# A change to a kernel

A Trainium2 kernel in raw Bass. Each change is traced through the code before it is run; then its result is given, and at the end why.

## The inputs

From the reference program:

~~~python
D_MODEL = 1024
BATCH = 1
SEQ = 512
DEPTH = 4
N_MIXERS = 3
N_A_LAYERS = (DEPTH + 2) // 3
N_B_LAYERS = (DEPTH + 1) // 3
N_C_LAYERS = DEPTH // 3
NORM_EPS = 1e-6
NEG_BIG = -1e30
LB_FLOOR = 1e-30
A_WIDTH = D_MODEL
A_HEAD_DIM = 128
A_HEADS = A_WIDTH // A_HEAD_DIM
A_CHUNK = 64
B_HEAD_DIM = 64
B_HEADS = D_MODEL // B_HEAD_DIM
B_WIDTH = B_HEADS * B_HEAD_DIM
DILATED_GROUPS = ((128, 1), (512, 4), (2048, 16))
B_N_GROUPS = len(DILATED_GROUPS)
ALIBI_MAX_EXP = 8.0
C_WIDTH = D_MODEL
C_CHUNK = 128
C_GROUPS = 8
C_GROUP_DIM = C_WIDTH // C_GROUPS
kernel_name = 'hybrid_hgrn2_dilated_gmlp'
_drawn_inputs = setup_inputs
def setup_inputs(seed: int = 0) -> dict:
    key = jax.random.key(seed)
    ks = jax.random.split(key, 16)
    nrm = jax.random.normal
    f32 = jnp.float32
    return {
        'x': nrm(ks[0], (BATCH, SEQ, D_MODEL), f32),
        'norm_w': 1.0 + 0.02 * nrm(ks[1], (DEPTH, D_MODEL), f32),
        'a_w_in': nrm(ks[2], (N_A_LAYERS, D_MODEL, 4 * A_WIDTH), f32) * D_MODEL ** -0.5,
        'a_lower_bounds': 0.1 * nrm(ks[3], (N_A_LAYERS, A_WIDTH), f32),
        'a_o_norm_w': 1.0 + 0.02 * nrm(ks[4], (N_A_LAYERS, A_HEAD_DIM), f32),
        'a_w_out': nrm(ks[5], (N_A_LAYERS, A_WIDTH, D_MODEL), f32) * A_WIDTH ** -0.5,
        'b_w_in': nrm(ks[6], (N_B_LAYERS, D_MODEL, (3 * B_N_GROUPS + 1) * B_WIDTH), f32) * D_MODEL ** -0.5,
        'b_q_norm_w': 1.0 + 0.02 * nrm(ks[7], (N_B_LAYERS, B_N_GROUPS, B_HEAD_DIM), f32),
        'b_k_norm_w': 1.0 + 0.02 * nrm(ks[8], (N_B_LAYERS, B_N_GROUPS, B_HEAD_DIM), f32),
        'b_w_out': nrm(ks[9], (N_B_LAYERS, B_WIDTH, D_MODEL), f32) * B_WIDTH ** -0.5,
        'c_w_in': nrm(ks[10], (N_C_LAYERS, D_MODEL, 3 * C_WIDTH), f32) * D_MODEL ** -0.5,
        'c_v_norm_w': 1.0 + 0.02 * nrm(ks[11], (N_C_LAYERS, C_WIDTH), f32),
        'c_v_norm_b': 0.02 * nrm(ks[12], (N_C_LAYERS, C_WIDTH), f32),
        'c_w_s': nrm(ks[13], (N_C_LAYERS, C_GROUPS, C_CHUNK, C_CHUNK), f32) * C_CHUNK ** -0.5,
        'c_b_s': 1.0 + 0.1 * nrm(ks[14], (N_C_LAYERS, C_GROUPS, C_CHUNK), f32),
        'c_w_out': nrm(ks[15], (N_C_LAYERS, C_WIDTH, D_MODEL), f32) * C_WIDTH ** -0.5,
    }
def setup_inputs(seed=0):
    import zlib
    import numpy as np
    out = dict(_drawn_inputs(seed))
    spreads = {}
    factors = {'a_lower_bounds': 8.0,
     'a_o_norm_w': 3.845,
     'b_q_norm_w': 8.0,
     'b_k_norm_w': 8.0,
     'c_v_norm_w': 8.0,
     'c_v_norm_b': 8.0}
    for name, (base, spread) in spreads.items():
        noise = np.random.default_rng([zlib.crc32(name.encode()), seed]).standard_normal(out[name].shape)
        drawn = base * np.exp(spread * noise) if base else spread * noise
        out[name] = __import__('jax').numpy.asarray(drawn.astype(out[name].dtype))
    for name, factor in factors.items():
        out[name] = (out[name] * factor).astype(out[name].dtype)
    return out
~~~

## The kernel

This version passes the check below. Parts that the changes do not touch are left out, as marked.

~~~python
from contextlib import ExitStack
import numpy as np
import concourse.bass as bass
from concourse import mybir
F32 = mybir.dt.float32
F32R = mybir.dt.float32r
U8 = mybir.dt.uint8
ALU = mybir.AluOpType
ACT = mybir.ActivationFunctionType
AX = mybir.AxisListType.X
P = 128
D = 1024
S = 512
KT = D // P
TT = S // P
HEADS = D // P
# ... lines 17 to 21 left out
A_PARTS = (1, 0, 2, 3)
B_PARTS = (0, 1, 3, 4, 2, 5, 8, 6, 7, 9)
B_RING = (0, 1, 4, 5, 2, 6, 7, 4, 5, 3)
A_CHUNKS, B_CHUNKS, OUT_CHUNKS = len(A_PARTS), len(B_PARTS), 8
# ... lines 26 to 31 left out
LEVELS = 7
QUADS = (2, 8, 32)
WINDOW = 32
WINDOWS = P // WINDOW
VISIT_ENDS = (WINDOWS, 2 * WINDOWS, 3 * WINDOWS, 4 * WINDOWS)
BLOCKS_OF = (((0, 0), (1, 0)), ((2, 0), (3, 0)), ((0, 1), (1, 1), (2, 1)), ((3, 1), (0, 2), (1, 2), (2, 2), (3, 2)))
# ... lines 38 to 47 stand in the diff
DIL = (1, 4, 16)
B_UNITS = 8
B_BANKS = B_UNITS + 2
V0_BANK, GATE_BANK = 4, 9
UNIT_BANK = (0, 1, 2, 3, 5, 6, 7, 8)
# ... lines 53 to 61 left out
LAYER_IN = (HEADS * A_CHUNKS, HEADS * B_CHUNKS, C_V_CHUNKS + C_UG_CHUNKS, HEADS * A_CHUNKS)
IN0 = [sum(LAYER_IN[:n]) + OUT_CHUNKS * n for n in range(4)]
# ... lines 64 to 77 left out
    last = C_V_CHUNKS + C_UG_CHUNKS - 2
# ... lines 79 to 82 left out
    ident = np.eye(P, dtype=np.float32)
# ... lines 84 to 89 left out
    at = 3 * WINDOW // 2
    for m in QUADS[:-1]:
        for blocks, back in (((1, 2, 3), 1), ((2, 3), 2), ((3,), 3)):
# ... lines 93 to 96 left out
    before = np.where(j >= i, j - i - P, MASKED)
# ... lines 98 to 106 left out
def build(nc, x, norm_w, a_w_in, a_lower_bounds, a_o_norm_w, a_w_out, b_w_in, b_q_norm_w, b_k_norm_w,
# ... lines 108 to 114 left out
    with ctx:
# ... lines 116 to 125 left out
        ident = sb("ident", [P, P])
# ... lines 127 to 135 left out
        def carve(start, *shape):
            n = int(np.prod(shape))
            assert start + n <= SCRATCH
            v = scratch[:, start:start + n]
            if len(shape) == 2:
                v = v.rearrange("p (a b) -> p a b", a=shape[0])
            if len(shape) == 3:
                v = v.rearrange("p (a b c) -> p a b c", a=shape[0], b=shape[1])
            return v, start + n
        zeros, ones_row = scratch[:, 0:P], scratch[0:1, P:2 * P]
# ... lines 146 to 152 stand in the diff
        a_gate, at = carve(at, 2, S)
# ... lines 154 to 160 stand in the diff
        a_ss, at = carve(at, 3, TT)
# ... lines 162 to 167 stand in the diff
        b_v0, at = carve(at, TT, P)
        b_sg, at = carve(at, S)
        b_g, at = carve(at, 2, S)
        b_lse, _ = carve(at, 2, S)
        b_s0, at = carve(at, 2, 2, 256)
        b_wt, _ = carve(at, 2, S)
        b_s1, at = carve(at, 2, 2, 256)
        b_s = (b_s0, b_s1)
        b_w, b_t = b_wt[:, 0], b_wt[:, 1]
        b_pt, at = carve(at, 2, S)
        b_p = (b_pt, b_qk[:, 0:2], b_pt, b_qk[:, 0:2])
        b_raw, at = carve(at, 3 * TT, 256)
        b_v, at = carve(at, 2, 2 * TT, P)
        b_vf, at = carve(at, S)
        b_sq, at = carve(at, S)
        b_dist, at = carve(at, 4 * P)
        b_d = b_lse[:, 0]
        b_ss, at = carve(at, 3 * TT * 4)
        b_rs, at = carve(at, 3 * TT * 4)
        b_m, at = carve(at, 4 * B_SLOTS)
        b_l, at = carve(at, 4 * B_SLOTS)
        b_rl, at = carve(at, 4 * B_SLOTS)
        b_lnl, at = carve(at, 4 * B_SLOTS)
        slope = sb("slope", [P, 48])
        at = 0
        c_v, at = carve(at, TT, D)
        c_base, at = carve(at, HEADS, P)
        c_ones, at = carve(at, P)
        c_ws, at = carve(at, HEADS, P)
        c_wt, at = carve(at, HEADS, P)
        c_bs, at = carve(at, HEADS, P)
        c_sp, at = carve(at, S)
        c_x2, at = carve(at, 2, S)
        c_z, at = carve(at, 2, S)
        c_u, at = carve(at, 2, S)
        c_g, at = carve(at, 2, S)
        c_st, at = carve(at, TT, 12)
        c_mv, at = carve(at, TT, 4)
        causal, at = carve(at, P)
        ps = [ctx.enter_context(nc.psum_tensor(f"ps{n}", [P, S], F32)) for n in (0, 1)]
        scores2 = ctx.enter_context(nc.psum_tensor("scores2", [P, 2 * S], F32))
        ps += [scores2[:, 0:S], scores2[:, S:2 * S]]
        ps += [ctx.enter_context(nc.psum_tensor(f"ps{n}", [P, S], F32)) for n in range(4, 8)]
        acc = ps[0:2]
        score = ps[2:4]
# ... lines 213 to 218 left out
        s_mask = sem("s_mask")
# ... lines 220 to 259 left out
        qk_done = sem("qk_done")
# ... lines 261 to 264 left out
        g_ready = sem("g_ready")
        sd_done = sem("sd_done")
        sd_spread = sem("sd_spread")
        kT_ready = sem("kT_ready")
# ... lines 269 to 271 left out
        keys_moved = sem("keys_moved")
        queries_moved = sem("queries_moved")
        far_done = sem("far_done")
        t_step = sem("t_step")
        rs_done = sem("rs_done")
        o_ready = sem("o_ready")
# ... lines 278 to 344 left out
        def static(v):
            return isinstance(v, int)
# ... lines 347 to 361 left out
        def h_banks(n, t):
            if t == 1:
                return score
# ... lines 365 to 370 stand in the diff
            return bank[:, k * 2 * P:(k + 1) * 2 * P]
        def by_token(tokens):
            return tokens.rearrange("p (a r) -> p r a", r=DIL[1])
        def by_residue(bank):
            return bank[:].rearrange("p (r a) -> p r a", r=DIL[1])
# ... lines 376 to 449 left out
        def _(pool):
            pool.dma_start(ident[:], c_ident).then_inc(s_ident, 16)
# ... lines 452 to 460 left out
            pool.dma_start(a_mask[:], c_masks).then_inc(s_mask, 16)
# ... lines 462 to 486 stand in the diff
                    layer_a(n // 3)
        @block.tensor
        def _(pe):
            def feature_step(bank, ring, k, tokens=slice(0, S)):
# ... lines 491 to 615 left out
            def layer_a(n, idx):
                H0 = HEADS * idx
                def body(j, par, proj, mix, end):
# ... lines 619 to 621 left out
                    later = not static(h) or h > H0
# ... lines 623 to 630 left out
                    def own_and_pairs():
                        pe.wait_ge(qk_done, h + 1)
                        if later:
                            pe.wait_ge(st_step, h * 3)
                        for at, wide in ((0, S), (S, S // 2)):
                            products = a_qk[:, at:at + wide].rearrange("p (t w c) -> p w t c", t=TT, w=WINDOWS)
                            for w in range(WINDOWS):
                                to = score[0][w * WINDOW:(w + 1) * WINDOW, at // 4:(at + wide) // 4]
                                last = nc.tensor.matmul(to, a_ones, products[:, w], start=True, stop=True)
                                if at:
# ... lines 641 to 674 stand in the diff
                        pe.wait_ge(keys_moved, h * LEVELS + LEVELS)
                        if later:
# ... lines 677 to 683 stand in the diff
                        pe.wait_ge(vT_done, h + 1)
                        pe.wait_ge(sd_done, h * KEPT + KEPT)
                        for t in range(TT - 1):
                            last = nc.tensor.matmul(score[0][:, t * P:(t + 1) * P], a_kt[:, t], a_vt[:, t],
                                                    start=True, stop=True)
                        last.then_inc(kv_ready, 1)
                    def values():
                        pe.wait_ge(sd_spread, h * SPREAD + SPREAD)
                        pe.wait_ge(st_step, h * 3 + 3)
                        if later:
                            pe.wait_ge(on_done, h)
                        for t in range(TT):
# ... lines 696 to 702 stand in the diff
                        pe.wait_ge(on_done, h)
# ... lines 704 to 708 left out
                    def bank_free(c):
                        first = static(i) and i == 0
                        if c == 0 and not first:
                            pe.wait_ge(v_act, i + H0)
# ... lines 713 to 718 left out
                    last_proj = static(i) and i == HEADS - 1
# ... lines 720 to 737 left out
                    def last_tile(*ks):
                        for k in ks:
                            if k == 0:
                                pe.wait_ge(sd_spread, h * SPREAD + SPREAD)
                            wide(n, k, (3,))
                    def second_tile(*ks):
                        for k in ks:
                            if k == 0:
                                pe.wait_ge(gate_done, h + 1)
                            wide(n, k, (1,))
# ... lines 748 to 766 stand in the diff
                        turn_k()
# ... lines 768 to 776 left out
                        return
# ... lines 778 to 786 stand in the diff
                    if last_proj:
                        for k in range(3):
                            steps[24 + k] = [lambda k=k: gate_bank(k)]
                    if end:
# ... lines 791 to 1053 left out
        def _(act):
# ... lines 1055 to 1130 left out
            def split_y(n, k):
                act.wait_ge(y_done, KT * n + k + 1)
                nc.scalar.activation(op_hi[:, k], y[:, k], ACT.Copy).then_inc(y_hi, 1)
# ... lines 1134 to 1138 left out
            def layer_a(n, idx):
                H0, A0, per = HEADS * idx, ACC0[n], len(A_PARTS)
                def body(j, par, proj, mix, end):
# ... lines 1142 to 1155 left out
                    if mix:
                        act.wait_ge(vT_ready, h + 1)
                        if later:
                            act.wait_ge(o_ready, h)
                        nc.scalar.activation(a_vt, turn[0][:].rearrange("p (t c) -> p t c", t=TT),
                                             ACT.Copy).then_inc(vT_done, 1)
                    def root(of):
                        act.wait_ge(oms_done, of + 1)
                        if not static(of) or of > 0:
                            act.wait_ge(rs_done, of)
                        nc.scalar.activation(a_ss[:, 1], a_ss[:, 0], ACT.Sqrt, scale=1.0 / P,
# ... lines 1167 to 1183 stand in the diff
                        last.then_inc(sd_spread, 1)
                    last_proj = static(i) and i == HEADS - 1
                    if mix and not proj:
# ... lines 1187 to 1196 stand in the diff
                                act.wait_ge(out_ready, OUT_UNITS * n)
                        else:
                            act.wait_ge(acc_ready, i * 4 + A0)
                        ring = a_last_ring if static(i) and i == HEADS - 1 else a_ring
                        split_chunks(IN0[n], per, j, par, (2, 3), ring)
                        act.wait_ge(acc_ready, i * 4 + (A0 + 1))
                        if not (static(i) and i < 2):
                            act.wait_ge(g_ready, i * G_STEPS + G_STEPS * (H0 - 1))
                        if not (static(i) and i + H0 == 0):
                            act.wait_ge(kf_done, i + H0)
                        nc.scalar.activation(a_t[:, par, 0:S], acc[0][:], ACT.Sigmoid)
                        nc.scalar.activation(a_sig[:, 2], acc[0][:], ACT.Sigmoid, scale=-1.0).then_inc(f_act, 1)
# ... lines 1209 to 1221 stand in the diff
                            split_chunks(IN0[n], per, j if par == 0 else j + 1, 1 - par, (0, 1), a_ring)
                    if mix:
                        act.wait_ge(kT_ready, h + 1)
                        if later:
# ... lines 1226 to 1335 left out
                    def gate():
                        act.wait_ge(acc_ready, i * B_BANKS + (B0 + B_BANKS))
                        if not (static(i) and i < 2):
                            act.wait_ge(bg_done, i - 1)
                        nc.scalar.activation(by_token(b_g[:, par]), by_residue(acc[1]), ACT.Copy).then_inc(bgate_done, 1)
# ... lines 1341 to 1497 left out
        def _(dve):
# ... lines 1499 to 1502 left out
            def split_lo_chunk(n0, per, j, par, c, rings):
                split_lo(landed(n0, per, j, par, c)[0], rings(par, c), chunk(n0, per, j, par, c))
            def split_lo_out(n, c):
                split_lo((OUT0[n] + c) % RAW, OUT_RING[c], OUT0[n] + c)
# ... lines 1507 to 1545 left out
            def split_y(n, k):
                dve.wait_ge(y_hi, KT * n + k + 1)
                nc.vector.tensor_tensor(op_lo[:, k], y[:, k], op_hi[:, k].bitcast(F32),
                                        ALU.subtract).then_inc(y_lo, 1)
# ... lines 1550 to 1607 left out
            def layer_a(n, idx):
                H0 = HEADS * idx
# ... lines 1610 to 1613 left out
                def body(j, par, proj, mix, end):
                    i = j * 2 + par
# ... lines 1616 to 1621 stand in the diff
                    def forget():
                        dve.wait_ge(f_act, i + (H0 + 1))
                        one_minus, floor = bound[:, 1, idx, bass.ds(i, 1)], bound[:, 0, idx, bass.ds(i, 1)]
                        nc.vector.tensor_scalar(a_t[:, par, 0:S], a_t[:, par, 0:S], one_minus, floor, ALU.mult, ALU.add)
                        nc.vector.tensor_scalar(a_k[:, par], a_sig[:, 2], one_minus, None, ALU.mult).then_inc(kf_done, 1)
                        dve.wait_ge(kf_done, i + (H0 + 1))
                    def decays(which):
                        for s in which:
                            size = S >> s
                            at = 2 * S - 2 * size
                            pairs = a_t[:, par, at:at + size].rearrange("p (b u) -> p b u", u=2)
                            nc.vector.tensor_tensor(a_t[:, par, at + size:at + size + size // 2],
                                                    pairs[:, :, 0], pairs[:, :, 1], ALU.mult).then_inc(t_step, 1)
                            dve.wait_ge(t_step, i * LEVELS + (LEVELS * H0 + s + 1))
                    def query():
                        dve.wait_ge(q_act, i + (H0 + 1))
                        nc.vector.tensor_tensor(a_q[:, par], acc[1][:], a_sig[:, 0], ALU.mult).then_inc(q_done, 1)
                    def products():
                        q, k = a_q[:, par], a_k[:, par]
                        dve.wait_ge(q_done, i + (H0 + 1))
                        nc.vector.tensor_tensor(a_qk[:, 0:S], q, k, ALU.mult)
                        nc.vector.tensor_tensor(q, q, a_t[:, par, 0:S], ALU.mult).then_inc(qf_done, 1)
                    def pair_products():
                        q, k = a_q[:, par], a_k[:, par]
                        dve.wait_ge(qf_done, i + (H0 + 1))
                        nc.vector.tensor_tensor(a_qk[:, S:], q.rearrange("p (b u) -> p b u", u=2)[:, :, 1],
                                                k.rearrange("p (b u) -> p b u", u=2)[:, :, 0],
# ... lines 1649 to 1694 stand in the diff
                        nc.vector.copy_predicated(a_sw, mask, of).then_inc(sd_done, 1)
                    def keep_pairs():
                        to = a_sw.rearrange("p t (b u) -> p t b u", u=2)[:, :, :, 1]
                        mask = a_mask[:, WINDOW:3 * WINDOW // 2].unsqueeze(1).to_broadcast([P, TT, WINDOW // 2])
                        of = score[0][:, P:3 * P // 2].rearrange("p (t b) -> p t b", t=TT)
                        nc.vector.copy_predicated(to, mask, of).then_inc(sd_done, 1)
                    def keep_quad(r, back):
# ... lines 1702 to 1709 stand in the diff
                        nc.vector.copy_predicated(to, mask.unsqueeze(1).to_broadcast([P, TT, nb, wide]),
                                                  of).then_inc(sd_done, 1)
                    def carry():
                        dve.wait_ge(kv_ready, h + 1)
                        if later:
                            dve.wait_ge(o_ready, h)
                        nc.vector.tensor_copy(a_st[:, 0], score[0][:, 0:P]).then_inc(st_step, 1)
                        for t in (1, 2):
                            dve.wait_ge(st_step, h * 3 + t)
                            decay = a_t[:, prev, 2 * S - 8 + t:2 * S - 7 + t]
# ... lines 1720 to 1722 left out
                    def o_squares(of):
                        dve.wait_ge(sq_done, of + 1)
                        nc.vector.tensor_reduce(a_ss[:, 0], a_sq, AX, ALU.add).then_inc(oms_done, 1)
                    def o_norm(of):
                        dve.wait_ge(oroot_done, of + 1)
                        nc.vector.reciprocal(a_ss[:, 2], a_ss[:, 1]).then_inc(rs_done, 1)
                        dve.wait_ge(rs_done, of + 1)
                        if not static(of) or of > H0:
                            dve.wait_ge(oT_ready, of)
                        nc.vector.tensor_tensor(a_on, obank[:].rearrange("p (t c) -> p t c", t=TT),
                                                a_ss[:, 2].unsqueeze(2).to_broadcast([P, TT, P]),
                                                ALU.mult).then_inc(on_done, 1)
                    def into_y():
                        dve.wait_ge(oT_ready, h)
                        nc.vector.scalar_tensor_tensor(y[:, i - 2], turn[1][:], vec[:, 16 + idx:17 + idx],
# ... lines 1738 to 1848 stand in the diff
                dve.wait_ge(s_dist, 16)
                def body(j, par, proj, mix, end):
                    i = j * 2 + par
                    h = i - 1
                    prev = 1 - par
                    later = not static(h) or h > 0
                    def unit(u):
                        bank = acc[UNIT_BANK[u] % 2]
# ... lines 1857 to 1956 left out
                    def gate():
                        dve.wait_ge(sg_done, h + 1)
                        nc.vector.tensor_tensor(b_sg, b_sg, b_g[:, prev], ALU.mult).then_inc(bg_done, 1)
                    def into_y():
                        dve.wait_ge(mg_sub, h + 1)
                        dve.wait_ge(w_sig, h + 1)
                        nc.vector.tensor_tensor(b_d, b_d, b_w, ALU.mult).then_inc(mg_mul, 1)
                        dve.wait_ge(mg_mul, h + 1)
                        nc.vector.tensor_tensor(b_d, b_d, b_t, ALU.add).then_inc(mg_add, 1)
                        dve.wait_ge(mg_add, h + 1)
                        dve.wait_ge(bg_done, h + 1)
                        nc.vector.tensor_tensor(y[:, h], b_d, b_sg, ALU.mult).then_inc(y_done, 1)
# ... lines 1969 to 2168 left out
~~~

## The check

Each version is built for the chip and then run in the instruction-level simulator with its race detector on. The run must end, and the outputs must be finite and agree with the reference within bounds. A version can fail by a data race, a semaphore race, a deadlock, NaN or inf, wrong values, a read of memory that it has not written, or a refusal by the build. The simulator fills memory that was never written with NaN and refuses most reads of bytes that still belong to an earlier tile. The race detector takes semaphore waits and drains, with what follows from them, as order. Queue order serves between TensorE's matmuls and transposes, except in the row-tile case below; on another engine it does not order a compute instruction's write after an earlier compute instruction's read, whatever the distance. It also counts as data races, when nothing orders them, two engines on one PSUM bank and 32-partition quadrant, reads included; two matmuls from different row tiles of one tiling mode into one bank and quadrant; and two Pool instructions in which different Q7 cores both read or both write the same 16 partitions, the cores being counted from each operand's start partition. A wait on an engine's compute instruction covers its earlier compute instructions. Most reads of SBUF or PSUM bytes last written under another tensor's name are refused, padding included.

## Change 1, to the kernel above

~~~diff
--- before.py
+++ after.py
@@ -38,10 +38,12 @@
 BLOCK_ORDER = ((0, 0), (1, 0), (2, 0), (3, 0), (2, 1), (3, 1), (3, 2), (0, 1), (1, 1), (2, 2), (3, 3), (3, 4))
 G_STEPS = VISIT_ENDS[-1]
 KEPT = 2 + 3 * (len(QUADS) - 1)
+MOVES = 5
 SPREAD = 2
 QUAD_MASK = 3 * WINDOW // 2
+QUAD_AT = ((1, 0), (0, 192), (1, 192))
 MASKS = WINDOW + WINDOW // 2 + QUAD_MASK * (len(QUADS) - 1)
-SCRATCH = 15024
+SCRATCH = 15664
 SMALL_CONSTANTS = 10
 GELU_SCALE = 2 * (2 / np.pi) ** 0.5
 MASKED = -3e38
@@ -146,7 +148,7 @@
         at = 0
         a_qq, at = carve(at, 6, S)
         a_qq = a_qq.rearrange("p (h x) s -> p h x s", h=2)
-        a_q, a_far, a_farthest = a_qq[:, :, 0], a_qq[:, :, 1], a_qq[:, :, 2]
+        a_q, a_k12 = a_qq[:, :, 0], a_qq[:, :, 2]
         a_k, at = carve(at, 2, S)
         a_t, at = carve(at, 2, 2 * S)
         a_v, at = carve(at, 2, S)
@@ -154,7 +156,6 @@
         a_sig, at = carve(at, 3, S)
         a_vt, at = carve(at, TT, P)
         a_sd, at = carve(at, TT, P)
-        a_kt, at = carve(at, 3, P)
         a_st, at = carve(at, 3, P)
         a_sq, at = carve(at, TT, P)
         a_on, at = carve(at, TT, P)
@@ -162,6 +163,9 @@
         a_qk, at = carve(at, S + S // 2)
         a_sw, at = carve(at, TT, WINDOW)
         a_ones, at = carve(at, WINDOW)
+        a_q1, at = carve(at, 2, S)
+        a_q2, at = carve(at, 3, S)
+        a_kt = a_q2[:, 1, 0:3 * P].rearrange("p (t c) -> p t c", t=3)
         a_mask = sb("a_mask", [P, MASKS], U8)
         at = 0
         b_qk, at = carve(at, 6, S)
@@ -365,6 +369,13 @@
             if t == 2:
                 return (obank, spare)
             return turn
+        def q_level(r, side):
+            return (a_qq[:, side], a_q1, a_q2)[r]
+        def k_level(r, side):
+            return (a_k[:, side], a_k12[:, 0], a_k12[:, 1])[r]
+        def totals(side, m, u):
+            start = 2 * S - 2 * S // m
+            return a_t[:, side, start:start + S // m].rearrange("p (b u) -> p b u", u=u)
         def keys_from(u):
             return P if u == 0 else 0
         def slot_half(bank, k):
@@ -462,25 +473,41 @@
             def layer_a(idx):
                 H0 = HEADS * idx
                 def body(j, par, proj, mix, end):
-                    h = j * 2 + par + (H0 - 1)
-                    prev = 1 - par
-                    def move_keys(n):
+                    head = j * 2 + par + H0
+                    def move_keys(n, k):
                         m = 1 << n
                         nb = S // (2 * m)
-                        start = 2 * S - 2 * S // m
-                        decay = a_t[:, prev, start:start + 2 * nb].rearrange("p (b u) -> p b u", u=2)[:, :, 1]
-                        k = a_k[:, prev].rearrange("p (b u m) -> p b u m", u=2, m=m)[:, :, 0, :]
-                        if n:
-                            pool.wait_ge(keys_moved, h * LEVELS + n)
-                        nc.gpsimd.tensor_tensor(k, k, decay.unsqueeze(2).to_broadcast([P, nb, m]),
+                        k = k.rearrange("p (b u m) -> p b u m", u=2, m=m)[:, :, 0, :]
+                        nc.gpsimd.tensor_tensor(k, k, totals(par, m, 2)[:, :, 1].unsqueeze(2).to_broadcast([P, nb, m]),
                                                 ALU.mult).then_inc(keys_moved, 1)
-                    if mix:
-                        pool.wait_ge(qk_done, h + 1)
-                        move_keys(0)
-                        for r in range(len(QUADS)):
-                            pool.wait_ge(g_ready, h * G_STEPS + VISIT_ENDS[1 + r])
-                            move_keys(2 * r + 1)
-                            move_keys(2 * r + 2)
+                    def next_keys(r):
+                        m = QUADS[r]
+                        nb = S // (4 * m)
+                        pool.wait_ge(keys_moved, head * LEVELS + 2 * r + 1)
+                        k, to = (k_level(x, par).rearrange("p (b u m) -> p b u m", u=4, m=m) for x in (r, r + 1))
+                        near = totals(par, m, 4).rearrange("p b (v u) -> p b v u", u=2)[:, :, :, 1]
+                        far = totals(par, 2 * m, 2)[:, :, 1].unsqueeze(2).to_broadcast([P, nb, m])
+                        nc.gpsimd.tensor_tensor(to[:, :, 3], k[:, :, 3],
+                                                a_ones[:, 0:m].unsqueeze(1).to_broadcast([P, nb, m]), ALU.mult)
+                        nc.gpsimd.tensor_tensor(to[:, :, 1], k[:, :, 1], far, ALU.mult)
+                        nc.gpsimd.tensor_tensor(to[:, :, 2], k[:, :, 2],
+                                                near[:, :, 1].unsqueeze(2).to_broadcast([P, nb, m]), ALU.mult)
+                        nc.gpsimd.tensor_tensor(to[:, :, 0], k[:, :, 0],
+                                                near[:, :, 0].unsqueeze(2).to_broadcast([P, nb, m]),
+                                                ALU.mult).then_inc(keys_moved, 1)
+                        pool.wait_ge(keys_moved, head * LEVELS + 2 * r + 2)
+                        nc.gpsimd.tensor_tensor(to[:, :, 0], to[:, :, 0], far, ALU.mult).then_inc(keys_moved, 1)
+                    if proj:
+                        pool.wait_ge(qk_done, head + 1)
+                        move_keys(0, a_k[:, par])
+                        next_keys(0)
+                        if head:
+                            pool.wait_ge(kT_ready, head)
+                        next_keys(1)
+                        pool.wait_ge(g_ready, head * G_STEPS + VISIT_ENDS[3])
+                        for n in (5, 6):
+                            pool.wait_ge(keys_moved, head * LEVELS + n)
+                            move_keys(n, k_level(2, par))
                 iterations(body)
             for n in range(layers):
                 if n % 3 == 0:
@@ -641,34 +668,33 @@
                                     last.then_inc(g_ready, 1)
                     def quad_scores(r):
                         m = QUADS[r]
-                        bank = score[(r + 1) % 2]
                         pe.wait_ge(far_done, h * 6 + 2 * r + 2)
                         pe.wait_ge(keys_moved, h * LEVELS + 2 * r + 1)
                         if r == 0 and later:
                             pe.wait_ge(sd_spread, h * SPREAD)
-                        if r:
-                            pe.wait_ge(sd_done, h * KEPT + (2, 5)[r - 1])
+                        queries, of_keys = q_level(r, prev), k_level(r, prev)
                         if m == WINDOW:
-                            ends = [0] * WINDOWS
+                            ends = [QUAD_AT[r][1]] * WINDOWS
                             for group, n in BLOCK_ORDER:
                                 t, w = BLOCKS_OF[group][n]
                                 keys = slice(t * P + w * m, t * P + (w + 1) * m)
                                 start, wide = ends[group], (3 - w) * m
                                 ends[group] += wide
-                                last = nc.tensor.matmul(bank[group * m:(group + 1) * m, start:start + wide],
-                                                        a_k[:, prev, keys],
-                                                        a_qq[:, prev, 0:3 - w, keys.start + m:keys.stop + m],
+                                last = nc.tensor.matmul(score[1][group * m:(group + 1) * m, start:start + wide],
+                                                        of_keys[:, keys],
+                                                        queries[:, 0:3 - w, keys.start + m:keys.stop + m],
                                                         start=True, stop=True)
                                 if n + 1 == len(BLOCKS_OF[group]):
                                     last.then_inc(g_ready, 1)
                             return
+                        bank, at = score[QUAD_AT[r][0]], QUAD_AT[r][1]
                         for t in range(TT):
                             for w in range(WINDOWS):
                                 rows = slice(w * WINDOW, (w + 1) * WINDOW)
                                 keys = slice(t * P + w * WINDOW, t * P + (w + 1) * WINDOW)
-                                of = a_qq[:, prev, 0:2, keys].rearrange("p x (h c) -> p x h c", c=4 * m)[:, :, :, m:]
-                                to = bank[rows, t * 48:t * 48 + 48]
-                                last = nc.tensor.matmul(to, a_k[:, prev, keys], of, start=True, stop=True)
+                                of = queries[:, 0:2, keys].rearrange("p x (h c) -> p x h c", c=4 * m)[:, :, :, m:]
+                                to = bank[rows, at + t * 48:at + t * 48 + 48]
+                                last = nc.tensor.matmul(to, of_keys[:, keys], of, start=True, stop=True)
                                 if t == TT - 1:
                                     last.then_inc(g_ready, 1)
                     def turn_k():
@@ -677,7 +703,7 @@
                             pe.wait_ge(kT_done, h)
                         for t in range(TT - 1):
                             last = nc.tensor.transpose(spare[:, t * P:(t + 1) * P],
-                                                       a_k[:, prev, t * P:(t + 1) * P], ident[:])
+                                                       k_level(2, prev)[:, t * P:(t + 1) * P], ident[:])
                         last.then_inc(kT_ready, 1)
                     def states():
                         pe.wait_ge(kT_done, h + 1)
@@ -696,7 +722,7 @@
                             to = obank[:, t * P:(t + 1) * P]
                             last = nc.tensor.matmul(to, a_sd[:, t], a_vt[:, t], start=True, stop=(t == 0))
                             if t:
-                                last = nc.tensor.matmul(to, a_q[:, prev, t * P:(t + 1) * P], a_st[:, t - 1],
+                                last = nc.tensor.matmul(to, a_q2[:, 0, t * P:(t + 1) * P], a_st[:, t - 1],
                                                         start=False, stop=True)
                         last.then_inc(o_ready, 1)
                     def turn_o():
@@ -748,19 +774,20 @@
                     def second_half(*ks):
                         for k in ks:
                             wide(n, k, (2, 3))
+                    def scores():
+                        own_and_pairs()
+                        for r in range(len(QUADS)):
+                            quad_scores(r)
                     if mix and not proj:
-                        own_and_pairs()
-                        quad_scores(0)
+                        scores()
                         turn_v()
                         gate_bank(3, 4, 5, 6, 7)
-                        quad_scores(1)
                         first_tile(0, 1)
                         second_tile(0, 1)
                         first_tile(2)
                         second_tile(2)
                         first_tile(3)
                         second_tile(3)
-                        quad_scores(2)
                         first_tile(4)
                         second_tile(4)
                         first_tile(5)
@@ -778,9 +805,7 @@
                     steps = {}
                     if mix:
                         steps[1] = [turn_v]
-                        for r, at in ((0, 4), (1, 11), (2, 17)):
-                            steps[at] = [lambda r=r: quad_scores(r)]
-                        steps[4].insert(0, own_and_pairs)
+                        steps[6] = [scores]
                         steps[21] = [turn_k]
                         steps[23] = [states]
                         steps[27] = [values]
@@ -1167,17 +1192,18 @@
                                              bias=eps[:]).then_inc(oroot_done, 1)
                     def spread_windows():
                         act.wait_ge(sd_done, h * KEPT + KEPT)
-                        if later:
-                            act.wait_ge(o_ready, h)
                         for w in range(WINDOWS):
                             of = slice(w * WINDOW, (w + 1) * WINDOW)
                             last = nc.scalar.activation(a_sd[of, :, of], a_sw[of], ACT.Copy)
                         last.then_inc(sd_spread, 1)
                     def keep_blocks():
                         act.wait_ge(g_ready, h * G_STEPS + G_STEPS)
+                        if later:
+                            act.wait_ge(o_ready, h)
                         for group, tiles, w, at in ((0, slice(0, 2), 0, 0), (1, slice(2, 4), 0, 0), (2, slice(0, 3), 1, 0),
                                                     (3, slice(3, 4), 1, 0), (3, slice(0, 4), 2, 64)):
                             wide, count = (3 - w) * WINDOW, tiles.stop - tiles.start
+                            at += QUAD_AT[-1][1]
                             of = score[1][group * WINDOW:(group + 1) * WINDOW, at:at + count * wide]
                             last = nc.scalar.activation(a_sd[w * WINDOW:(w + 1) * WINDOW, tiles, (w + 1) * WINDOW:],
                                                         of.rearrange("p (t c) -> p t c", t=count), ACT.Copy)
@@ -1187,10 +1213,10 @@
                         freed_y(0, 1, 2)
                         gate_sigmoid()
                         freed_y(3, 4, 5)
+                        keep_blocks()
                         root(h - 1)
                         split_out(n, (4,))
                         spread_windows()
-                        keep_blocks()
                     if proj:
                         if static(i) and i == 0:
                             if n:
@@ -1209,13 +1235,12 @@
                         if last_proj:
                             split_out(n, (0,))
                         if mix:
+                            keep_blocks()
                             spread_windows()
                         act.wait_ge(acc_ready, i * 4 + (A0 + 2))
                         if not (static(i) and i + H0 == 0):
                             act.wait_ge(q_done, i + H0)
                         nc.scalar.activation(a_sig[:, 0], acc[1][:], ACT.Sigmoid).then_inc(q_act, 1)
-                        if mix:
-                            keep_blocks()
                         if last_proj:
                             split_out(n, (1,))
                         else:
@@ -1616,6 +1641,7 @@
                     h = i + (H0 - 1)
                     prev = 1 - par
                     later = not static(h) or h > H0
+                    head = i + H0
                     def gate():
                         dve.wait_ge(g_act, h + 1)
                         nc.vector.tensor_tensor(a_gate[:, prev], acc[1][:], a_sig[:, 1], ALU.mult).then_inc(gate_done, 1)
@@ -1649,46 +1675,52 @@
                                                 ALU.mult).then_inc(qk_done, 1)
                     def taken(g):
                         dve.wait_ge(g_ready, h * G_STEPS + VISIT_ENDS[g])
-                    def move_queries(n):
+                    def kept(count):
+                        dve.wait_ge(sd_done, h * KEPT + count)
+                    def move_queries(n, q, of, side, before):
                         m = 1 << n
                         nb = S // (2 * m)
-                        start = 2 * S - 2 * S // m
-                        decay = a_t[:, prev, start:start + 2 * nb].rearrange("p (b u) -> p b u", u=2)[:, :, 0]
-                        q = a_q[:, prev].rearrange("p (b u m) -> p b u m", u=2, m=m)[:, :, 1, :]
-                        nc.vector.tensor_tensor(q, q, decay.unsqueeze(2).to_broadcast([P, nb, m]),
+                        if before:
+                            dve.wait_ge(queries_moved, of * MOVES + before)
+                        q = q.rearrange("p (b u m) -> p b u m", u=2, m=m)[:, :, 1, :]
+                        nc.vector.tensor_tensor(q, q, totals(side, m, 2)[:, :, 0].unsqueeze(2).to_broadcast([P, nb, m]),
                                                 ALU.mult).then_inc(queries_moved, 1)
-                    def moved(n):
-                        dve.wait_ge(queries_moved, h * LEVELS + n)
-                    def kept(count):
-                        dve.wait_ge(sd_done, h * KEPT + count)
                     def far_queries(r):
                         m = QUADS[r]
                         nb = S // (4 * m)
-                        start = 2 * S - 2 * S // m
-                        decay = a_t[:, prev, start:start + 4 * nb].rearrange("p (b u) -> p b u", u=4)
-                        q = a_q[:, prev].rearrange("p (b u m) -> p b u m", u=4, m=m)
-                        far = a_far[:, prev].rearrange("p (b u m) -> p b u m", u=4, m=m)
-                        moved(2 * r + 1)
-                        to = slice(2, 4) if m < WINDOW else slice(1, 3)
-                        nc.vector.tensor_tensor(far[:, :, to], q[:, :, 2:4],
-                                                decay[:, :, 1:3].unsqueeze(3).to_broadcast([P, nb, 2, m]),
+                        dve.wait_ge(queries_moved, head * MOVES + r + 1)
+                        q, far = (q_level(r, par)[:, x].rearrange("p (b u m) -> p b u m", u=4, m=m) for x in range(2))
+                        nc.vector.tensor_tensor(far[:, :, 1:3], q[:, :, 2:4],
+                                                totals(par, m, 4)[:, :, 1:3].unsqueeze(3).to_broadcast([P, nb, 2, m]),
                                                 ALU.mult).then_inc(far_done, 1)
                     def farthest_queries(r):
                         m = QUADS[r]
                         nb = S // (4 * m)
-                        start = 2 * S - 2 * S // m
-                        decay = a_t[:, prev, start:start + 4 * nb].rearrange("p (b u) -> p b u", u=4)
-                        far = a_far[:, prev].rearrange("p (b u m) -> p b u m", u=4, m=m)
-                        dve.wait_ge(far_done, h * 6 + 2 * r + 1)
-                        to, of = far[:, :, 1], far[:, :, 3]
+                        far = q_level(r, par)[:, 1].rearrange("p (b u m) -> p b u m", u=4, m=m)
+                        dve.wait_ge(far_done, head * 6 + 2 * r + 1)
+                        to = far[:, :, 3]
                         if m == WINDOW:
-                            to, of = a_farthest[:, prev].rearrange("p (b u m) -> p b u m", u=4, m=m)[:, :, 1], far[:, :, 2]
-                        nc.vector.tensor_tensor(to, of,
-                                                decay[:, :, 1].unsqueeze(2).to_broadcast([P, nb, m]),
+                            to = a_q2[:, 2].rearrange("p (b u m) -> p b u m", u=4, m=m)[:, :, 1]
+                        nc.vector.tensor_tensor(to, far[:, :, 2],
+                                                totals(par, m, 4)[:, :, 1].unsqueeze(2).to_broadcast([P, nb, m]),
                                                 ALU.mult).then_inc(far_done, 1)
+                    def next_queries(r):
+                        m = QUADS[r]
+                        nb = S // (4 * m)
+                        q, far = (q_level(r, par)[:, x].rearrange("p (b u m) -> p b u m", u=4, m=m) for x in range(2))
+                        to = q_level(r + 1, par)[:, 0].rearrange("p (b u m) -> p b u m", u=4, m=m)
+                        first = totals(par, m, 4)[:, :, 0]
+                        if r == 1 and head:
+                            dve.wait_ge(o_ready, head)
+                        nc.vector.tensor_copy(to[:, :, 0], q[:, :, 0])
+                        nc.vector.tensor_tensor(to[:, :, 1], q[:, :, 1], first.unsqueeze(2).to_broadcast([P, nb, m]), ALU.mult)
+                        dve.wait_ge(far_done, head * 6 + 2 * r + 2)
+                        nc.vector.tensor_tensor(to[:, :, 2:4], far[:, :, 1:4:2],
+                                                first.unsqueeze(2).unsqueeze(3).to_broadcast([P, nb, 2, m]),
+                                                ALU.mult).then_inc(queries_moved, 1)
                     def spread_before():
                         if later:
-                            dve.wait_ge(sd_spread, h * SPREAD - 1)
+                            dve.wait_ge(sd_spread, h * SPREAD)
                     def keep_own():
                         mask = a_mask[:, 0:WINDOW].unsqueeze(1).to_broadcast([P, TT, WINDOW])
                         of = score[0][:, 0:P].rearrange("p (t c) -> p t c", t=TT)
@@ -1702,8 +1734,9 @@
                         m = QUADS[r]
                         nb = WINDOW // (4 * m)
                         to = a_sw.rearrange("p t (b c) -> p t b c", c=4 * m)[:, :, :, back * m:]
-                        of = score[(r + 1) % 2][:, 0:192].rearrange("p (t x b c) -> p t x b c", t=TT, x=2, b=nb)
-                        of = (of[:, :, 0], of[:, :, 1, :, m:], of[:, :, 1, :, 0:m])[back - 1]
+                        of = score[QUAD_AT[r][0]][:, QUAD_AT[r][1]:QUAD_AT[r][1] + 192]
+                        of = of.rearrange("p (t x b c) -> p t x b c", t=TT, x=2, b=nb)
+                        of = (of[:, :, 0], of[:, :, 1, :, 0:2 * m], of[:, :, 1, :, 2 * m:])[back - 1]
                         at = 3 * WINDOW // 2 + QUAD_MASK * r + (0, 24, 40)[back - 1]
                         wide = 4 * m - back * m
                         mask = a_mask[:, at:at + nb * wide].rearrange("p (b c) -> p b c", b=nb)
@@ -1738,111 +1771,104 @@
                                                        a_gate[:, par], ALU.mult, ALU.mult).then_inc(y_done, 1)
                     last_proj = static(i) and i == HEADS - 1
                     ring = a_last_ring if last_proj else a_ring
-                    if mix:
-                        move_queries(0)
-                        if static(h) and h == 0:
-                            dve.wait_ge(s_mask, 16)
-                        far_queries(0)
-                        farthest_queries(0)
-                        if proj:
-                            gate()
-                        else:
-                            split_lo_out(n, 2)
-                    if proj:
-                        split_lo_chunk(IN0[n], len(A_PARTS), j, par, 2, ring)
-                    if end and not (mix and not proj):
+                    def keep(*which):
+                        for n in which:
+                            if n:
+                                kept(n)
+                            if n == 0:
+                                keep_own()
+                            elif n == 1:
+                                keep_pairs()
+                            else:
+                                keep_quad((n - 2) // 3, (n - 2) % 3 + 1)
+                    if mix and not proj:
+                        split_lo_out(n, 2)
+                        split_lo_out(n, 3)
+                        split_y(n, 0)
+                        split_y(n, 1)
+                        spread_before()
+                        taken(1)
+                        keep(0)
+                        split_y(n, 2)
+                        keep(1, 2, 3, 4)
+                        gate()
+                        split_y(n, 3)
+                        taken(2)
+                        keep(5)
+                        taken(3)
+                        move_queries(5, a_q2[:, 0], h, prev, 3)
+                        keep(6)
+                        move_queries(6, a_q2[:, 0], h, prev, 4)
+                        keep(7)
+                        o_squares(h - 1)
+                        split_y(n, 4)
+                        split_y(n, 5)
+                        o_norm(h - 1)
                         into_y()
-                    for r in range(len(QUADS)):
-                        if mix and r == 0:
-                            spread_before()
-                            taken(1)
-                            move_queries(1)
-                            keep_own()
-                            kept(1)
-                            moved(2)
-                            move_queries(2)
-                            keep_pairs()
-                            kept(2)
-                            far_queries(1)
-                            if proj:
-                                keep_quad(0, 1)
-                                kept(3)
-                            farthest_queries(1)
-                            if not proj:
-                                split_lo_out(n, 3)
-                                split_y(n, 0)
-                                keep_quad(0, 1)
-                                kept(3)
-                                split_y(n, 1)
-                            keep_quad(0, 2)
-                            kept(4)
-                            if not proj:
-                                gate()
-                            else:
-                                split_lo_chunk(IN0[n], len(A_PARTS), j, par, 3, ring)
-                            keep_quad(0, 3)
-                        elif mix:
-                            taken(1 + r)
-                            if r + 1 < len(QUADS):
-                                kept(2 + 3 * r)
-                            move_queries(2 * r + 1)
-                            if r + 1 < len(QUADS):
-                                keep_quad(r, 1)
-                                kept(3 + 3 * r)
-                            moved(2 * r + 2)
-                            move_queries(2 * r + 2)
-                            if r + 1 < len(QUADS):
-                                keep_quad(r, 2)
-                                kept(4 + 3 * r)
-                                far_queries(r + 1)
-                                keep_quad(r, 3)
-                                farthest_queries(r + 1)
-                            elif proj:
-                                query()
-                            else:
-                                o_norm(h - 1)
-                        if proj:
-                            if r == 0:
-                                if not mix:
-                                    split_lo_chunk(IN0[n], len(A_PARTS), j, par, 3, ring)
-                                if last_proj:
-                                    split_lo_out(n, 0)
-                            if r == 1:
-                                forget()
-                                decays((0, 1, 2))
-                            if r == 2:
-                                if not mix:
-                                    query()
-                                decays((3, 4))
-                        if mix and not proj:
-                            if r == 0:
-                                split_y(n, 2)
-                                split_y(n, 3)
-                            if r == 1:
-                                o_squares(h - 1)
-                                split_y(n, 4)
-                                split_y(n, 5)
-                            if r == 2:
-                                into_y()
-                    if proj:
-                        products()
-                        decays((5, 6))
-                    if proj:
-                        pair_products()
-                    if mix:
                         carry()
-                    if mix and not proj:
                         split_y(n, 6)
                         for c in (4, 5, 6):
                             split_lo_out(n, c)
+                        o_squares(h)
+                        o_norm(h)
+                        return
+                    if mix:
+                        gate()
+                    if proj:
+                        split_lo_chunk(IN0[n], len(A_PARTS), j, par, 2, ring)
+                    if end:
+                        into_y()
+                    if not proj:
+                        return
+                    if mix:
+                        if static(h) and h == 0:
+                            dve.wait_ge(s_mask, 16)
+                        spread_before()
+                        taken(1)
+                        keep(0)
+                    split_lo_chunk(IN0[n], len(A_PARTS), j, par, 3, ring)
+                    if mix:
+                        keep(1)
+                    if last_proj:
+                        split_lo_out(n, 0)
+                    forget()
+                    for level in range(3):
+                        if mix:
+                            keep(2 + level)
+                        decays((level,))
+                    if mix:
+                        taken(2)
+                        keep(5)
+                        taken(3)
+                        move_queries(5, a_q2[:, 0], h, prev, 3)
+                        keep(6)
+                        move_queries(6, a_q2[:, 0], h, prev, 4)
+                        keep(7)
+                    query()
+                    decays((3, 4))
+                    products()
+                    decays((5, 6))
+                    pair_products()
+                    if mix:
+                        carry()
                     if last_proj:
                         split_lo_out(n, 1)
-                    elif proj:
+                    else:
                         for c in (0, 1):
                             split_lo_chunk(IN0[n], len(A_PARTS), j if par == 0 else j + 1, 1 - par, c, a_ring)
+                    move_queries(0, a_q[:, par], head, par, 0)
+                    far_queries(0)
+                    farthest_queries(0)
                     if mix and not last_proj:
                         o_squares(h)
+                    next_queries(0)
+                    if mix and not last_proj:
                         o_norm(h)
+                    for r in range(1, len(QUADS)):
+                        far_queries(r)
+                        farthest_queries(r)
+                        if r == 1:
+                            next_queries(1)
                 iterations(body)
             def layer_b(n):
                 B0 = ACC0[n]
~~~

### Trace

1. Hunks.
- Constants: `MOVES = 5`, `QUAD_AT`, `SCRATCH` +640.
- Carve: `a_k12` replaces `a_far`/`a_farthest`; new `a_q1`, `a_q2`; `a_kt` aliases `a_q2[:, 1, 0:384]`.
- Helpers `q_level`, `k_level`, `totals`.
- Pool: key moves run at `proj` for `head`, out of place through `next_keys`; `keys_moved`, `qk_done`, `kT_ready`, `g_ready`.
- PE `quad_scores`: banks and offsets from `QUAD_AT`; the `sd_done` wait is removed.
- `turn_k` reads `k_level(2, prev)`; `values` reads `a_q2[:, 0]`; `scores` at step 6.
- ACT: the `o_ready` wait moves to `keep_blocks`, which now precedes `spread_windows`.
- DVE: new move, far and next functions, `keep`, new body order.

2. Space. The A carve loses 384 floats and gains 2·512 + 3·512 = 2560, net +2176. `SCRATCH` grows by 640 floats (2560 bytes). Printed A sizes: `a_qq` 3072, `a_k` 1024, `a_t` 2048, `a_v` 1024, `a_gate` 1024, `a_sig` 1536, `a_vt` 512, `a_sd` 512, `a_st` 384, `a_sq` 512, `a_on` 512, `a_ss` 12, `a_qk` 768, `a_sw` 128, `a_ones` 32, `a_q1` 1024, `a_q2` 1536. The sum is 15660 ≤ 15664, so the `carve` assert holds. The SBUF total cannot be formed from the printed lines.

3. Layout. `a_qq[:, side]` has three slots. Slot 0 is q, slot 1 is far at level 0, and slot 2 is `a_k12[:, side]`. So level-1 keys live in `a_qq[:, 0, 2]` and level-2 keys in `a_qq[:, 1, 2]`, single-buffered for all heads. `a_q1` and `a_q2` are single-buffered too. Each reuse across heads needs its own order.

4. Counts per head. `keys_moved`: move 0 gives 1, `next_keys(0)` 2 and 3, `next_keys(1)` 4 and 5, moves 5 and 6 give 6 and 7, equal to `LEVELS`. PE waits for 1, 3, 5 and, in `turn_k`, 7. `queries_moved`: move 0, next 0, next 1, moves 5 and 6 make 5 = `MOVES`; the waits `head*5 + r + 1` and `before` 3 and 4 fit. `far_done` gives 6, `g_ready` 4·4 = 16, `sd_done` 8 = `KEPT`, `sd_spread` 2. With `spread_windows` now second, `spread_before` waiting `h*2` covers the previous head's reads of `a_sw`.

5. PSUM columns. Is the removed `sd_done` wait needed? `score[0]`: own 0:128, pairs 128:192, r=1 192:384. `score[1]`: r=0 0:192, r=2 from 192; group 3 takes 64 + 4·32 = 192, ending at 384, inside 512. The columns are disjoint, but the check counts bank and quadrant.
- `keep(0)`, `keep(1)` read `score[0]` after `taken(1)`, which is `g_ready ≥ h*16 + VISIT_ENDS[1] = h*16 + 8`.
- Increments for h=0: own and pairs 1..4, `quad_scores(0)` 5..8, `quad_scores(1)` 9..12, `quad_scores(2)` 13..16.
- So `taken(1)` covers PE through r=0 only.

6. Does `quad_scores(1)` overlap those reads? It writes `score[QUAD_AT[1][0]]` = `score[0]`, `bank[rows, 192 + t*48 : ...]`, on all four quadrants. Its waits are `far_done ≥ h*6 + 4` and `keys_moved ≥ h*7 + 3`. Both are produced in the previous iteration, where this head was projected, before the DVE reaches `keep(0)`. The removed `pe.wait_ge(sd_done, h * KEPT + (2, 5)[r - 1])` was the line that put `keep_own` and `keep_pairs` before this write. `scores()` issues r=1 directly after r=0.
- On the DVE side, i=1, h=0: `gate`, `split_lo_chunk(…2…)`, `s_mask`, `spread_before` (no wait, `later` false), `taken(1)`, `keep_own` reading `score[0][:, 0:P]` on 128 partitions.
- `gate` waits `g_act` for the gate bank of the previous projection, and the chunk split waits on ACT's split. Neither follows PE step 6 of this iteration through a printed line.
- No wait orders the PE writes to `score[0]` at 192:384 against the DVE read of `score[0]` at 0:128. The Trainium skill's page "PSUM — Partial Sum Buffer" states that two engines on one bank and quadrant collide even at disjoint columns. This is a race on the first mixed head.

7. Is step 6's reading of the increments certain? The line under `if at:` in `own_and_pairs` is `last.then_inc(g_ready, 1)`, once per window, four in all. The r<2 path increments at `t == TT - 1`, four; the r=2 path once per group, four. The total matches `G_STEPS = 16`, so 8 is the end of r=0.

8. Same question on `score[1]`. `keep(2..4)` are `keep_quad(0, ·)` reading `score[1][:, 0:192]` with only `kept(n)` and the earlier `taken(1)`. `quad_scores(2)` writes `score[1]` from 192, waiting on `far_done` and `keys_moved` alone. In the `proj` path `forget()` stands before `keep(2)` and waits `f_act`, which follows `acc_ready ≥ i*4 + A0 + 1`; if that bank completes after step 6, PE order covers these reads. The step numbering is left out. In the last iteration (`mix and not proj`) `keep(1, 2, 3, 4)` stands behind `split_y`, which waits `y_hi`; ACT raises it after its `vT_ready` wait, and PE issues `turn_v()` after `scores()`. ACT's `keep_blocks` reading `score[1]` after `g_ready ≥ 16` can also meet DVE's `keep(2..4)` on that bank, since the `sd_done` wait now comes after it, in `spread_windows`. That is a second reader pair with nothing between them.

9. Values. `far[1:3] = q[2:4] · T[1:3]` gives q2·T1 and q3·T2; `far[3] = far[2]·T1`. The PE operand drops slot 0 (`[..., m:]`), leaving far 1, 2, 3; `keep_quad` takes `0:2m` for back 2 and `2m:` for back 3, as needed. `next_queries` gives q0, q1·T0, far1·T0, far3·T0, equal to the two old moves. Keys: k0·T1·(T2T3), k1·(T2T3), k2·T3, k3, also equal. For r=2, `queries[:, 0:3-w, next window]` reads far slots 1, 2 and farthest slot 1, all written.

10. Reuse of single buffers. `a_q2[:, 0]` is rewritten after `o_ready ≥ head`, closing the read in `values`. `a_kt` in `a_q2[:, 1]`: ACT writes it after `kT_ready`, which follows the r=2 matmuls; `far_queries(2)` overwrites it after that `o_ready` wait, which follows `states`. Level-2 keys wait `kT_ready ≥ head`. Level-1 keys: Pool waits `qk_done`, which the DVE raises after `taken(3)` of the previous head. `a_q1` is written after the same `taken(3)`. These close.

11. Deadlock. Pool's `g_ready ≥ head*16 + 16` is met by PE step 6 of the next iteration, which needs `keys_moved` 5, raised before that wait. PE r=2 needs `far_done` from the end of the previous DVE body, which needs `o_ready` from PE step 27 of that same earlier iteration. ACT's `spread_windows` needs `keep(7)`, which follows `forget` (`f_act`, raised earlier) and precedes `query`. No cycle appears. `if head:` on Pool takes a possibly symbolic value; how the builder treats that is not printed, and `if r == 1 and head` is alike.

12. Weighing. Counts, layout and arithmetic agree, and the carve fits. The fault met first is step 6: `keep_own` reads bank `score[0]` after `g_ready ≥ 8`, while `quad_scores(1)` writes that bank with its `sd_done` wait gone. It is unordered on every schedule, from h=0. The `score[1]` pairs of step 8 rank after it. A build refusal over SBUF space or the truth test on `head` is possible but rests on unseen lines. The forecast is a data race through a PSUM bank conflict.

Verdict before the run: it fails with a data race (chance of passing: 6 in 100).

### Result

The version failed with a data race.

~~~text
PsumBankConflict: PSUM bank conflict (core 0): DVE READ(scores2) and the earlier PE WRITE(scores2) both use PSUM bank 2, partitions 0-31, and nothing orders them: the earlier instruction is PE instruction #256 and engine DVE is only synchronized with PE instructions through #243.
Prior Instruction I-1130 :  PE Matmult out=[dt.float32@scores2_set+336:[[1024, 32], [1, 48]]] in=[dt.float32@scratch_set+13492:[[15664, 128], [512, 2], [1, 24]], dt.float32@scratch_set+1408:[[15664, 128], [1, 32]]] start_tensor_calc=True stop_tensor_calc=True tile_size=(128, 32) tile_position=(0, 0)  update:S[g_ready]++1
Current Instruction I-11808 : DVE CopyPredicated wait:S[g_ready]>=8 out=[dt.float32@scratch_set+12940:[[15664, 128], [1, 128]]] in=[dt.uint8@a_mask_set:[[144, 128], [0, 4], [1, 32]], dt.float32@scores2_set:[[1024, 128], [1, 128]]]  update:S[sd_done]++1
~~~

## Trying a fix

Step 6 found it: the PE write at scores2+336 is `quad_scores(1)` (192 + 3*48), the DVE read is `keep_own` behind `g_ready` >= 8. `scores()` runs unbroken, so the keeps must wait for 16. Step 8's readers of `score[1]` need `sd_done` + 5 in `keep_blocks`.

~~~diff
--- before.py
+++ after.py
@@ -1198,4 +1198,5 @@
                         last.then_inc(sd_spread, 1)
                     def keep_blocks():
+                        act.wait_ge(sd_done, h * KEPT + 5)
                         act.wait_ge(g_ready, h * G_STEPS + G_STEPS)
                         if later:
@@ -1788,5 +1789,5 @@
                         split_y(n, 1)
                         spread_before()
-                        taken(1)
+                        taken(3)
                         keep(0)
                         split_y(n, 2)
@@ -1825,5 +1826,5 @@
                             dve.wait_ge(s_mask, 16)
                         spread_before()
-                        taken(1)
+                        taken(3)
                         keep(0)
                     split_lo_chunk(IN0[n], len(A_PARTS), j, par, 3, ring)
~~~

All score matmuls then precede DVE's first read, and ACT reads `score[1]` only after `keep(4)`. In the `proj` path DVE needs nothing later from PE to reach 16; in the last iteration its `split_y` needs `turn_v()`, which PE issues after `scores()` without waiting for the keeps; `keep(4)` needs only `f_act` and splits that ACT issues before `keep_blocks`, so no cycle appears. No count or space changes. A fault that the first one hid, in buffer reuse or at a layer boundary in left-out lines, remains the main risk; passing is somewhat more likely than not. Chance of passing: 66 in 100.

The patched version passed the check.

The run confirms that the waits close the reported pair without a deadlock; it was not run on a chip. The patch cures the fault. It also gives up an overlap that the rule allows, that of `keep(0)` and `keep(1)` with r=2, which writes the other bank. "the keeps must wait for 16" is too much for `keep(0)` and `keep(1)`: `g_ready` ≥ 12 ends r=1. "needs only `f_act` and splits" is false: `g_ready`, `g_act` and, later, `sd_spread` count too, and so does `oT_ready` where `into_y()` comes first. For the last iteration the claim that ACT issues the splits before `keep_blocks` rests on left-out lines; there only the end of the run bears it out. No run tested the `keep_blocks` hunk alone.

## Why change 1 failed

The deciding rule is in the Trainium skill's page "PSUM — Partial Sum Buffer": two engines on one bank and quadrant collide even at disjoint columns. Before the change, `pe.wait_ge(sd_done, h * KEPT + (2, 5)[r - 1])` held r=1 back until both keeps of `score[0]` had finished.

On a chip an overlap raises `PSUM_COLLISION` and mostly gives the reader wrong data, by that page. Overlap is likely, since r=1 follows r=0 directly; not run.

The trace in hindsight. Steps 5 and 6 decided it. One phrase in step 6 is false: "before the DVE reaches `keep(0)`" holds for `far_done`, but `keys_moved ≥ h*7 + 3` comes from Pool and no printed wait orders it with `keep(0)`. The finding stands.

The message bears out the sizes of step 2 up to `a_qk`: `a_sw` starts at 12940. The build settles the SBUF and `if head:` doubts of steps 2 and 11. Both `score[1]` pairs of step 8 are closed in the patched version; neither was reported. Step 8's `forget()` cover and step 10's ACT write of `a_kt` rested on left-out lines.

To carry over. When a change packs several matmul outputs into disjoint columns of one PSUM bank and drops a wait, check each VectorE or ScalarE read against every matmul into that bank and quadrant, not only into its own columns: either the read waits for the matmul, or the matmul waits for the read. Check the two reading engines against each other on that bank as well.
